# A change to a kernel

A Trainium2 kernel in raw Bass for eight cores. Each change is traced through the code before it is run; then its result is given, and at the end why.

## The inputs

From the reference program:

~~~python
D_MODEL = 1024
BATCH = 8
SEQ = 4096
DEPTH = 4
N_META = 16
N_A_LAYERS = DEPTH // 2
N_B_LAYERS = DEPTH - N_A_LAYERS
RET_HEADS = 4
RET_QK_DIM = D_MODEL // RET_HEADS
RET_V_DIM = 2 * D_MODEL // RET_HEADS
RET_CHUNK = 128
RET_PROJ = 2 * RET_HEADS * RET_QK_DIM + 2 * RET_HEADS * RET_V_DIM
SWA_HEADS = 16
SWA_KV_HEADS = 4
SWA_GROUP = SWA_HEADS // SWA_KV_HEADS
SWA_HEAD_DIM = 64
SWA_WINDOW = 128
FFN_HIDDEN = -(-8 * D_MODEL // (3 * 256)) * 256
RMS_EPS = 1e-6
GN_EPS = 1e-6
kernel_name = "retnet_yoco_swa_sink_alibi_meta_trunk"
def setup_inputs(seed: int = 0) -> dict:
    key = jax.random.key(seed)
    ks = jax.random.split(key, 14)
    resid_scale = (2.0 * DEPTH) ** -0.5
    def nrm(k, shape, fan_in, scale=1.0):
        return jax.random.normal(k, shape, jnp.float32) * (scale * fan_in ** -0.5)
    def gain(k, shape):
        return 1.0 + 0.02 * jax.random.normal(k, shape, jnp.float32)
    return {
        "x": jax.random.normal(ks[0], (BATCH, SEQ, D_MODEL), jnp.float32),
        "meta_tokens": jax.random.normal(ks[1], (N_META, D_MODEL), jnp.float32),
        "mix_norm": gain(ks[2], (DEPTH, D_MODEL)),
        "ffn_norm": gain(ks[3], (DEPTH, D_MODEL)),
        "ret_w_in": nrm(ks[4], (N_A_LAYERS, D_MODEL, RET_PROJ), D_MODEL),
        "ret_w_out": nrm(ks[5], (N_A_LAYERS, RET_HEADS * RET_V_DIM, D_MODEL), RET_HEADS * RET_V_DIM, resid_scale),
        "kv_norm": gain(ks[6], (D_MODEL,)),
        "kv_w": nrm(ks[7], (D_MODEL, 2 * SWA_KV_HEADS * SWA_HEAD_DIM), D_MODEL),
        "swa_w_q": nrm(ks[8], (N_B_LAYERS, D_MODEL, SWA_HEADS * SWA_HEAD_DIM), D_MODEL),
        "swa_w_o": nrm(ks[9], (N_B_LAYERS, SWA_HEADS * SWA_HEAD_DIM, D_MODEL), SWA_HEADS * SWA_HEAD_DIM, resid_scale),
        "swa_sinks": 0.5 * jax.random.normal(ks[10], (N_B_LAYERS, SWA_HEADS), jnp.float32),
        "ffn_w_in": nrm(ks[11], (DEPTH, D_MODEL, 2 * FFN_HIDDEN), D_MODEL),
        "ffn_w_out": nrm(ks[12], (DEPTH, FFN_HIDDEN, D_MODEL), FFN_HIDDEN, resid_scale),
        "final_norm": gain(ks[13], (D_MODEL,)),
    }
~~~

## The kernel

This version passes the check below. Parts that the changes do not touch are left out, as marked.

~~~python
import contextlib
import numpy as np
import concourse.bass as bass
import concourse.mybir as mybir
from concourse.bass_utils import run_bass_kernel_spmd
F32 = mybir.dt.float32
BF16 = mybir.dt.bfloat16
AF = mybir.ActivationFunctionType
ALU = mybir.AluOpType
AX = mybir.AxisListType
D = 1024
SEQ = 4096
NMETA = 16
RH, DK, DV = 4, 256, 512
FH = 2816
NFC = FH // 128
NGRP = 8
RMS_EPS = 1e-6
GN_EPS = 1e-6
BIG = 1.0e30
SLAB = 4096
def slab_plan():
    plan = []
    for l in range(2):
        for h in range(4):
            for w in ("qk", "v", "g"):
                plan.append((("ret", l, w, h), 4096))
        for s in range(4):
            plan.append((("ret", l, "o", s), 4096))
        for s in range(11):
            plan.append((("ffn", l, "in", s), 4096))
        for s in range(8):
            plan.append((("ffn", l, "out", s), NFC * 128))
    for s in range(2):
        plan.append((("kv", 0, "k", s), 2048))
    plan.append((("kv", 0, "v", 0), 2048))
    for l in range(2, 4):
        for s in range(4):
            plan.append((("swa", l, "q", s), 2048))
        for s in range(4):
            plan.append((("swa", l, "o", s), 2048))
        for s in range(11):
            plan.append((("ffn", l, "in", s), 4096))
        for s in range(8):
            plan.append((("ffn", l, "out", s), NFC * 128))
    return plan
PLAN = slab_plan()
SID = {k: i for i, (k, n) in enumerate(PLAN)}
SCOLS = [n for k, n in PLAN]
NSLAB = len(PLAN)
def _b_in(W, cols_list):
    K = W.shape[0] // 128
    out = np.zeros((128, SLAB), np.float32)
    o4 = out[:, : len(cols_list) * K * 128].reshape(128, len(cols_list), K, 128)
    Wr = W.reshape(K, 128, W.shape[1])
    for jj, cols in enumerate(cols_list):
        o4[:, jj] = Wr[:, :, cols].transpose(1, 0, 2)
    return out
def _a_in(W, col0, ncols):
    K = W.shape[0] // 128
    out = np.zeros((128, SLAB), np.float32)
    o3 = out[:, : K * ncols].reshape(128, K, ncols)
    o3[:] = W.reshape(K, 128, W.shape[1])[:, :, col0:col0 + ncols].transpose(1, 0, 2)
    return out
def _b_out(W, dchunks):
    NF = W.shape[0] // 128
    out = np.zeros((128, SLAB), np.float32)
    o4 = out[:, : len(dchunks) * NF * 128].reshape(128, len(dchunks), NF, 128)
    Wr = W.reshape(NF, 128, W.shape[1])
    for ii, dc in enumerate(dchunks):
        o4[:, ii] = Wr[:, :, dc * 128:(dc + 1) * 128].transpose(1, 0, 2)
    return out
def build_slabs(ret_w_in, ret_w_out, kv_w, swa_w_q, swa_w_o, ffn_w_in, ffn_w_out):
    wsl = np.zeros((NSLAB, 128, SLAB), np.float32)
    ar = np.arange(128)
    a64 = np.arange(64)
    for i, (key, n) in enumerate(PLAN):
        kind, l, what, s = key
        if kind == "ret":
            Wi = ret_w_in[l]
            if what == "qk":
# ... lines 82 to 87 left out
            else:
                wsl[i] = _b_out(ret_w_out[l], [2 * s, 2 * s + 1])
        elif kind == "ffn":
            if what == "in":
                cl = []
                for pp in range(2):
                    j = 2 * s + pp
                    cl.append(j * 128 + ar)
                    cl.append(FH + j * 128 + ar)
                wsl[i] = _b_in(ffn_w_in[l], cl)
            else:
# ... lines 99 to 111 left out
C_IDENT = 0
C_XS = 128
C_KS = C_XS + 512
C_MASK = C_KS + 512
C_NDM = C_MASK + 128
C_GCOL = C_NDM + 16
C_SINK = C_GCOL + 80
NCS = C_SINK + 32
C_NDW = NCS
NCW = C_NDW + 272
def ret_consts():
    hh = np.arange(RH, dtype=np.float32)
    lg = np.log1p(-np.exp2(-5.0 - hh)).astype(np.float32)
    return lg
# ... lines 126 to 152 left out
CELL = 64
class Space:
    def __init__(self, nbytes, cell=CELL):
        self.cell = cell
        n = (nbytes + cell - 1) // cell
        self.lw = [None] * n
        self.rd = [None] * n
def _dsz(dt):
    return 2 if dt == BF16 else 4
def cells_of(ap, CELL=CELL):
# ... lines 163 to 166 left out
    free = list(dims[1:])
    if not free:
        runs = [(off, 1)]
    else:
# ... lines 171 to 181 left out
        for st, ct in outer:
            if st == 0:
                continue
            starts = [s + k * st for s in starts for k in range(ct)]
            if len(starts) > 512:
                break
        if len(starts) > 512:
            lo = off
            hi = off + sum(st * (ct - 1) for st, ct in free) + 1
            runs = [(lo, hi - lo)]
        else:
            runs = [(s, blen) for s in starts]
    cells = set()
    for s, ln in runs:
        b0 = s * dsz
# ... lines 197 to 199 left out
def hpush(h, x):
    h.append(x)
    i = len(h) - 1
    while i:
        j = (i - 1) >> 1
        if h[j] <= x:
            break
        h[i] = h[j]
        i = j
    h[i] = x
def hpop(h):
    top = h[0]
    x = h.pop()
    n = len(h)
    if n:
        i = 0
        while True:
            j = 2 * i + 1
            if j >= n:
                break
            if j + 1 < n and h[j + 1] < h[j]:
                j += 1
            if h[j] >= x:
# ... lines 223 to 227 left out
class Op:
    __slots__ = ("eng", "fn", "deps", "who", "inc", "embed", "dur", "prio", "lag", "waits", "end", "start")
class Prog:
    ENGS = ("PE", "ACT", "DVE", "POOL", "SP")
    LAT = {"PE": 0.23, "ACT": 0.12, "DVE": 0.12, "POOL": 0.14, "SP": 0.0}
    def __init__(self, nc, sb_bytes):
        self.nc = nc
        self.ops = []
        self.sp = {"SB": Space(sb_bytes), "PSUM": Space(16384, 2048)}
        self.dram = {}
        self.streams = {k: [] for k in self.ENGS}
        self.cnt = {}
        self.bonus = 0
        self.ninstr = 0
    def _space(self, ap):
        s = str(ap.space)
        return self.sp["PSUM" if "PSUM" in s else "SB"]
    def emit(self, eng, fn, reads=(), writes=(), dr=(), dw=(), chan=None, embed=False, dur=0.1, lag=None):
        n = len(self.ops)
        deps = set()
        racc = []
        wacc = []
        for ap in reads:
            sp = self._space(ap)
            cs = cells_of(ap, sp.cell)
            racc.append((sp, cs))
            lwl = sp.lw
            for c in cs:
                if lwl[c] is not None:
                    deps.add(lwl[c])
        for ap in writes:
            sp = self._space(ap)
            cs = cells_of(ap, sp.cell)
            wacc.append((sp, cs))
            lwl = sp.lw
            rdl = sp.rd
            for c in cs:
                if lwl[c] is not None:
                    deps.add(lwl[c])
                if rdl[c]:
                    deps.update(rdl[c])
        for k in dr:
            st = self.dram.get(k)
            if st and st["lw"] is not None:
                deps.add(st["lw"])
        for k in dw:
            st = self.dram.get(k)
            if st:
                if st["lw"] is not None:
                    deps.add(st["lw"])
                deps.update(st["rd"])
        for sp, cs in racc:
            rdl = sp.rd
            for c in cs:
# ... lines 282 to 284 left out
                else:
                    rd.add(n)
        for sp, cs in wacc:
            lwl = sp.lw
            rdl = sp.rd
            for c in cs:
                lwl[c] = n
                rdl[c] = None
        for k in dr:
            self.dram.setdefault(k, {"lw": None, "rd": set()})["rd"].add(n)
        for k in dw:
            self.dram[k] = {"lw": n, "rd": set()}
        deps.discard(n)
        op = Op()
        op.eng = eng
        op.fn = fn
        op.deps = deps
        op.who = chan if chan is not None else eng
        op.inc = 16 if chan is not None else 1
        op.embed = embed
        op.dur = dur
        op.lag = self.LAT[eng] if lag is None else lag
        op.prio = n - self.bonus
        self.ops.append(op)
        return n
    def schedule(self):
        ops = self.ops
        N = len(ops)
        succ = [[] for _ in range(N)]
        left = [0] * N
        for i, op in enumerate(ops):
            left[i] = len(op.deps)
            for d in op.deps:
                succ[d].append(i)
        ready = [0.0] * N
        pend = {e: [] for e in self.ENGS}
# ... lines 321 to 327 left out
        for _ in range(N):
            best = None
            for e in self.ENGS:
                if avail[e]:
                    t = free[e]
                elif pend[e]:
                    t = max(free[e], pend[e][0][0])
                else:
                    continue
# ... lines 337 to 340 left out
            av = avail[e]
            while pe and pe[0][0] <= t:
                r, p, i = hpop(pe)
                hpush(av, (p, i))
# ... lines 345 to 347 left out
            if op.inc == 16:
                free[e] = t + 0.06
                s = max(t, dma_free)
                dma_free = s + op.dur
                end = dma_free + 2.0 + op.lag
# ... lines 353 to 355 left out
            op.end = end
            order.append(i)
            for j in succ[i]:
                o2 = ops[j]
# ... lines 360 to 365 left out
        self.order = order
        self.makespan = max(o.end for o in ops)
        pos = [None] * N
        cnt = self.cnt
        waited = {k: {} for k in self.ENGS}
        know = {}
        for i in order:
            op = ops[i]
            eng = op.eng
            need = {}
            for d in op.deps:
                p, v = pos[d]
                if p == eng and eng == "PE":
                    continue
                if need.get(p, 0) < v:
# ... lines 381 to 383 left out
            for p, v in sorted(need.items(), key=lambda kv: -know_size(know, kv)):
                if wd.get(p, 0) >= v:
                    continue
                wd[p] = v
                waits.append((p, v))
                kn = know.get((p, v))
                if kn:
# ... lines 391 to 396 left out
            know[(op.who, val)] = dict(wd)
            self.streams[eng].append((op.fn, waits, op.who, op.inc, op.embed))
            self.ninstr += 1 + len(waits)
    def replay(self, eng, e, sems):
        for fn, waits, who, inc, embed in self.streams[eng]:
            ws = list(waits)
            first = ws.pop() if (embed and ws) else None
            for p, v in ws:
                e.wait_ge(sems[p], v)
            ins = fn(e)
            if first is not None:
                ins._wait_ge(sems[first[0]], first[1])
            ins.then_inc(sems[who], inc)
def know_size(know, kv):
    return sum(know.get(kv, {}).values())
class Ring:
    def __init__(self, name, off, size, nchan):
        self.name, self.off, self.size, self.nchan = name, off, size, nchan
        self.pos = 0
        self.k = 0
    def take(self, n):
        if self.pos + n > self.size:
            self.pos = 0
        o = self.off + self.pos
        self.pos += n
        c = self.k % self.nchan
        self.k += 1
        return o, c
def build_program():
    nc = bass.Bass("TRN2", target_bir_lowering=False)
    x_d = nc.dram_tensor("x", [SEQ, D], F32, kind="ExternalInput").ap()
    meta_d = nc.dram_tensor("meta", [NMETA, D], F32, kind="ExternalInput").ap()
    wsl_d = nc.dram_tensor("wsl", [NSLAB, 128, SLAB], F32, kind="ExternalInput").ap()
    cst_d = nc.dram_tensor("cst", [128, NCW], F32, kind="ExternalInput").ap()
    out_d = nc.dram_tensor("out", [SEQ, D], F32, kind="ExternalOutput").ap()
    wsc_d = nc.dram_tensor("wsc", [NSLAB, 128, SLAB], BF16, kind="Internal").ap()
    std_d = nc.dram_tensor("std", [8, 128, 1024], F32, kind="Internal").ap()
    hsp_d = nc.dram_tensor("hsp", [2, 128, 4608], F32, kind="Internal").ap()
    class _A:
        off = 0
    def alloc(nbytes):
        o = (_A.off + 63) // 64 * 64
        _A.off = o + nbytes
        return o
# ... lines 441 to 467 left out
    SB_BYTES = _A.off
    assert SB_BYTES <= 212800, SB_BYTES
    es = contextlib.ExitStack()
    with es:
        ar_t = es.enter_context(nc.sbuf_tensor("arena", [128, SB_BYTES // 4], F32))
        ps_t = es.enter_context(nc.psum_tensor("psarena", [128, 8, 512], F32))
        AR = ar_t[:, :]
        ARB = AR.bitcast(BF16)
        PSF = ps_t[:, :, :].rearrange("p a b -> p (a b)")
        PSB = PSF.bitcast(BF16)
        def f32v(off, n):
            return AR[:, off // 4: off // 4 + n]
        def b16v(off, n):
            return ARB[:, off // 2: off // 2 + n]
        def psf(bank, boff, n):
            s = bank * 512 + boff // 4
            return PSF[:, s:s + n]
        def psb(bank, boff, n):
            s = bank * 1024 + boff // 2
            return PSB[:, s:s + n]
        P = Prog(nc, SB_BYTES + 64)
# ... lines 489 to 500 left out
        epsr = f32v(o_misc + 4, 1)
        xin = [f32v(o_gT + i * 4096, 1024) for i in range(2)]
        ost = [f32v(o_gT + 8192 + i * 4096, 1024) for i in range(2)]
        tt2 = [f32v(o_t + i * 2048, 512) for i in range(2)]
# ... lines 505 to 511 left out
        p_sb = [b16v(o_sm + 2304 + i * 576, 273) for i in range(3)]
        pT = [b16v(o_sm + 4032 + i * 768, 384) for i in range(3)]
        otok = b16v(o_sm + 6336, 1024)
        qT = [b16v(o_q + i * 1024, 512) for i in range(8)]
        class Part:
            pass
        def kvset(okb, ovt):
            s = Part()
            s.okb, s.ovt = okb, ovt
            s.KB = [b16v(okb + k * 1312, 656) for k in range(4)]
            s.Vt = [b16v(ovt + i * 512, 256) for i in range(6)]
            return s
        kv0 = kvset(o_KB, o_Vt)
        kv1 = kvset(o_Sf, o_Sf + 5248)
        Vbd = b16v(o_Vbd, 1024)
        pm4 = [b16v(o_pm4 + i * 128, 64) for i in range(2)]
        sm_i = [0]
        def small(n=1):
            i = sm_i[0]
            sm_i[0] = (i + 1) % 32
            return f32v(o_small + i * 64, n)
        rs16 = [f32v(o_small + (32 + i) * 64, 16) for i in range(2)]
        inv16 = [f32v(o_small + (34 + i) * 64, 16) for i in range(2)]
        h01 = [f32v(o_h01 + dc * W2 * 4, W2) for dc in range(8)]
        h01r = f32v(o_h01, 8 * W2).rearrange("p (d t) -> p d t", d=8)
        rstd01 = f32v(o_rstd, W2)
        xn01 = [b16v(o_xn + dc * W2 * 2, W2) for dc in range(8)]
        xnA = [x[:, 0:512] for x in xn01]
        xnB = [x[:, 512:1024] for x in xn01]
        sqA = [b16v(o_sqA + i * 1024, 512) for i in range(2)]
        sqB = [b16v(o_sqB + i * 1024, 512) for i in range(2)]
        hidA = [b16v(o_RF + i * 1024, 512) for i in range(22)]
        slots = []
        for s in range(3):
            p = Part()
            if s < 2:
                c0 = 16 + s * 512
                p.h = [x[:, c0:c0 + 512] for x in h01]
                p.hr = h01r[:, :, c0:c0 + 512]
                p.rstd = rstd01[:, c0:c0 + 512]
            else:
                p.h = [f32v(o_h2 + dc * 2048, 512) for dc in range(8)]
                p.hr = f32v(o_h2, 4096).rearrange("p (d t) -> p d t", d=8)
                p.rstd = f32v(o_rstd2, 512)
            p.pieces = [(0, 512)]
            slots.append(p)
        hd = Part()
        hd.h = h01
        hd.rstd = rstd01
        hd.pieces = [(0, 400), (400, 784), (784, 1040)]
        mt = Part()
        mt.h = [x[:, 0:16] for x in h01]
        mt.rstd = rstd01[:, 0:16]
        mt.pieces = [(0, 16)]
        xnp = [b16v(o_q + dc * 128, 64) for dc in range(8)]
        def nfree(ap):
            n = 1
            for st, ct in ap.ap[1:]:
                n *= ct
            return n
        def mm(out, lhsT, rhs, start, stop, skip=False):
            n = nfree(rhs)
            dur = max(n * 0.000417 + 0.003, 0.064)
            if skip:
                P.emit("PE", lambda e: e.matmul(out, lhsT=lhsT, rhs=rhs, start=start, stop=stop,
                                                skip_group_check=True), reads=[lhsT, rhs], writes=[out], dur=dur)
            else:
                P.emit("PE", lambda e: e.matmul(out, lhsT=lhsT, rhs=rhs, start=start, stop=stop),
                       reads=[lhsT, rhs], writes=[out], dur=dur)
        def tr(out, in_, ident):
            dur = 0.07 if in_.dtype == BF16 else 0.22
            P.emit("PE", lambda e: e.transpose(out, in_, ident), reads=[in_, ident], writes=[out], dur=dur)
        def act(out, in_, func, bias=None, scale=None, accum=None):
            rd = [in_]
            kw = {}
            dur = 0.17 + nfree(in_) * 0.00083
            if bias is not None:
                kw["bias"] = bias
                if not isinstance(bias, (int, float)):
                    rd.append(bias)
                    dur += 0.08
            if scale is not None:
                kw["scale"] = scale
                if not isinstance(scale, (int, float)):
                    rd.append(scale)
                    dur += 0.08
            wr = [out]
            if accum is not None:
                kw["accum_out"] = accum
                wr.append(accum)
                dur += 0.19
            P.emit("ACT", lambda e: e.activation(out, in_, func, **kw), reads=rd, writes=wr, embed=(accum is None),
                   dur=dur)
        def edur(eng, out, in0, two):
            n = nfree(out)
            if eng == "POOL":
                return 0.17 + n * 0.0019
            if out.dtype == BF16 and in0.dtype == BF16 and not two:
                return 0.16 + n * 0.00048
            return 0.12 + n * 0.0011
        def tt(eng, out, in0, in1, op):
            P.emit(eng, lambda e: e.tensor_tensor(out, in0, in1, op), reads=[in0, in1], writes=[out], embed=True,
                   dur=edur(eng, out, in0, True))
        def ts(eng, out, in0, s1, s2, op0, op1=None):
            rd = [in0] + [s for s in (s1, s2) if s is not None and not isinstance(s, (int, float))]
            dur = edur(eng, out, in0, False)
            if op1 is None:
                P.emit(eng, lambda e: e.tensor_scalar(out, in0, s1, None, op0), reads=rd, writes=[out], embed=True,
                       dur=dur)
            else:
                P.emit(eng, lambda e: e.tensor_scalar(out, in0, s1, s2, op0, op1), reads=rd, writes=[out], embed=True,
                       dur=dur)
        def stt(out, in0, scalar, in1, op0, op1):
            rd = [in0, in1] + ([] if isinstance(scalar, (int, float)) else [scalar])
            P.emit("DVE", lambda e: e.scalar_tensor_tensor(out, in0, scalar, in1, op0, op1), reads=rd, writes=[out],
                   embed=True, dur=edur("DVE", out, in0, True))
        def cp(eng, out, in_):
            if eng == "ACT":
                P.emit("ACT", lambda e: e.copy(out, in_), reads=[in_], writes=[out], embed=True,
                       dur=0.17 + nfree(in_) * 0.00083)
            else:
                P.emit(eng, lambda e: e.tensor_copy(out, in_), reads=[in_], writes=[out], embed=True,
                       dur=edur(eng, out, in_, False))
        def mset(eng, ap, val):
            P.emit(eng, lambda e: e.memset(ap, val), writes=[ap], dur=0.1 + nfree(ap) * 0.0009)
        def dma(eng, out, in_, chan, reads=(), writes=(), dr=(), dw=(), dur=2.0, extra=0.0):
            P.emit(eng, lambda e: e.dma_start(out=out, in_=in_), reads=reads, writes=writes, dr=dr, dw=dw, chan=chan,
                   dur=dur, lag=extra)
        ringM = Ring("m", o_ringM, 32768, 8)
        ringS = Ring("s", o_ringS, 8192, 6)
        converted = set()
        def ring_load(ring, key):
            sid = SID[key]
            n = SCOLS[sid]
            off, c = ring.take(2 * n)
            dst = b16v(off, n)
            if sid not in converted:
                converted.add(sid)
                dma("POOL", dst, wsl_d[sid][:, :n], "%sP%d" % (ring.name, c), writes=[dst], dur=n * 6.4 / 4096)
                dma("SP", wsc_d[sid][:, :n], dst, "%sW%d" % (ring.name, c), reads=[dst], dw=[("wsc", sid)],
                    dur=n * 3.2 / 4096)
            else:
                dma("SP", dst, wsc_d[sid][:, :n], "%sL%d" % (ring.name, c), writes=[dst], dr=[("wsc", sid)],
                    dur=n * 3.6 / 4096)
            return dst
        dma("SP", cst, cst_d[:, 0:NCS], "cst", writes=[cst])
        for i in range(2):
            dma("SP", ndw[i], cst_d[:, C_NDW:C_NDW + 272], "ndw%d" % i, writes=[ndw[i]])
        cp("DVE", ident_b, ident_f)
        mset("DVE", ones_b, 1.0)
        mset("DVE", negh, -0.5)
        mset("DVE", epsr, RMS_EPS)
        lg = ret_consts()
        gC = [float(np.exp(np.float32(lg[h]) * np.float32(128.0))) for h in range(4)]
        gM = [float(np.exp(np.float32(lg[h]) * np.float32(16.0))) for h in range(4)]
        slopes = [float(2.0 ** (-8.0 * (h + 1) / 16.0)) for h in range(16)]
        def stats_chunk(p, sq, dc, pc, bank):
            a, b = pc
            sb = sq[dc % 2][:, 0:b - a]
            act(sb, p.h[dc][:, a:b], AF.Square)
            mm(psf(bank, 0, b - a), ones_b, sb, dc == 0, dc == 7)
            if dc == 7:
                act(p.rstd[:, a:b], psf(bank, 0, b - a), AF.Ln, bias=epsr, scale=1.0 / D)
                act(p.rstd[:, a:b], p.rstd[:, a:b], AF.Exp, scale=-0.5)
        def norm(p, gi, out_list):
            for a, b in p.pieces:
                for dc in range(8):
                    stt(out_list[dc][:, a:b], p.h[dc][:, a:b], gcol[:, gi * 8 + dc:gi * 8 + dc + 1], p.rstd[:, a:b],
                        ALU.mult, ALU.mult)
        def resid(p, sq, i, pc, ps, bank):
            a, b = pc
            P.bonus = 4000
            tt("DVE", p.h[i][:, a:b], p.h[i][:, a:b], ps, ALU.add)
            stats_chunk(p, sq, i, pc, bank)
            P.bonus = 0
        class Rot:
            def __init__(self, banks):
                self.b, self.i = banks, 0
            def __call__(self):
                v = self.b[self.i % len(self.b)]
                self.i += 1
                return v
        t_i = [0]
        def ttile():
            t_i[0] += 1
            return tt2[t_i[0] % 2]
        def load_x(g, p, bufs, rot, eng):
            t0 = (g - 1) * 512
            for c in range(4):
                k = c % len(bufs)
                xi = bufs[k]
                dma(eng, xi, x_d[t0 + c * 128:t0 + (c + 1) * 128, :], "xin%d" % (g * 4 + c & 7), writes=[xi], dur=1.8,
                    extra=0.0 if eng == "SP" else 6.0)
                for half in range(2):
                    b = rot()
                    for q in range(4):
                        dc = half * 4 + q
                        tr(psf(b, q * 512, 128), xi[:, dc * 128:(dc + 1) * 128], ident_f)
                    cp("ACT" if half else "DVE", p.hr[:, half * 4:half * 4 + 4, c * 128:(c + 1) * 128],
                       psf(b, 0, 512).rearrange("p (d t) -> p d t", d=4))
        def load_meta(bank):
            xi = xin[1][0:16, :]
            dma("SP", xi, meta_d[:, :], "xinm", writes=[xi], dur=1.0)
            for dc in range(8):
                tr(psf(bank, dc * 64, 16), xi[:, dc * 128:(dc + 1) * 128], ident_f[0:16, 0:16])
            cp("DVE", h01r[:, :, 0:16], psf(bank, 0, 128).rearrange("p (d t) -> p d t", d=8))
        dR = Rot([0, 1, 2])
        scan_i = [0]
        def retbufs(oqk, ov, osg, ogT, nset, W, nch, omv=None, omg=None):
            r = Part()
            r.qk = [[b16v(oqk + s * 4 * W * 2 + i * W * 2, W) for i in range(4)] for s in range(nset)]
            r.v = [[b16v(ov + (s * nch + i) * 1024, 512) for i in range(nch)] for s in range(nset)]
            r.sg = [[b16v(osg + (s * nch + i) * 1024, 512) for i in range(nch)] for s in range(nset)]
            r.gT = [b16v(ogT + i * W * 2, W) for i in range(16)]
            r.gTr = b16v(ogT, 16 * W).rearrange("p (e t) -> p e t", e=16)
            if omv is not None:
                r.vm = b16v(omv, 512)[0:16, :]
                r.sgm = b16v(omg, 512)[0:16, :]
            return r
        rbA = retbufs(o_RF, o_RF + 8192, o_RF + 16384, o_gT, 2, 512, 4)
        x0 = o_RF
        rbH = retbufs(x0, x0 + 16640, x0 + 16640 + 16384, x0 + 51456, 2, W2, 8,
                      x0 + 16640 + 32768, x0 + 16640 + 33792)
        assert x0 + 51456 + 16 * W2 * 2 <= SB_BYTES
        hidH = [b16v(o_RF + i * W2 * 2, W2) for i in range(22)]
        def scan_out(i, m, o_ps, sgt, gts):
            st6 = small(6)
            mv = small(2)
            rs = small(1)
            nmr = small(1)
            P.emit("DVE", lambda e: e.bn_stats(st6[0:m, :], o_ps), reads=[o_ps], writes=[st6], embed=True, dur=0.69)
            P.emit("DVE", lambda e: e.bn_aggr(mv[0:m, :], st6[0:m, :]), reads=[st6], writes=[mv], embed=True, dur=0.18)
            ts("POOL", rs[0:m, :], mv[0:m, 1:2], GN_EPS, 4.0, ALU.add, ALU.mult)
            tt("POOL", rs[0:m, :], rs[0:m, :], negh[0:m, :], ALU.pow)
            ts("POOL", nmr[0:m, :], mv[0:m, 0:1], rs[0:m, :], -1.0, ALU.mult, ALU.mult)
            ob = onb[i % 2][0:m, :]
            gt = gated[i % 2][0:m, :]
            act(ob, o_ps, AF.Identity, bias=nmr[0:m, :], scale=rs[0:m, :])
            tt("POOL", gt, ob, sgt, ALU.mult)
            for ec in range(4):
                tr(psb(7, ec * 2 * m, m), gt[:, ec * 128:(ec + 1) * 128], ident_b[0:m, 0:m])
            cp("DVE", gts, psb(7, 0, 4 * m).rearrange("p (e t) -> p e t", e=4))
        def retention(l, p, xn, rb, chunks, meta, first, last, banks):
            norm(p, l, xn)
            def scan(h):
                pr = h % 2
                sidx = l * 4 + h
                S2 = Sf[pr]
                psS = PSF[:, 5 * 512:7 * 512]
                qk = rb.qk[pr]
                if meta:
                    i = scan_i[0]
                    scan_i[0] += 1
                    par = i % 2
                    for dck in range(2):
                        mm(psf(3, 0, 16)[0:16, :], qk[2 + dck][:, 0:16], qk[dck][:, 0:16], dck == 0, dck == 1)
                    for dck in range(2):
                        tr(psb(3, 1024 + dck * 256, 128)[0:16, :], qk[2 + dck][:, 0:16], ident_b)
                    tt("DVE", smT[par][0:16, 0:16], psf(3, 0, 16)[0:16, :], maskT[0:16, 0:16], ALU.mult)
                    ts("DVE", kz[par][0:16, :], psb(3, 1024, 256)[0:16, :], gM[h], None, ALU.mult)
                    o_ps = psf(4, 0, 512)[0:16, :]
                    mm(o_ps, smT[par][0:16, 0:16], rb.vm, True, True)
                    for dck in range(2):
                        mm(psf(5 + dck, 0, 512), kz[par][0:16, dck * 128:(dck + 1) * 128], rb.vm, True, True)
                    cp("DVE", S2, psS)
                    scan_out(i, 16, o_ps, rb.sgm, rb.gTr[:, h * 4:h * 4 + 4, 0:16])
                elif not first:
                    dma("ACT", S2, std_d[sidx], "sfl%d" % pr, writes=[S2], dr=[("std", sidx)], dur=1.8)
                sb_i = h * 4
                cp("ACT", Sbf[sb_i % 2], S2)
                nchk = len(chunks)
                for c in range(nchk):
                    i = scan_i[0]
                    scan_i[0] += 1
                    par = i % 2
                    cc = slice(chunks[c], chunks[c] + 128)
                    q2 = [qk[0][:, cc], qk[1][:, cc]]
                    k2 = [qk[2][:, cc], qk[3][:, cc]]
                    sc = psf(3, 0, 128)
                    for dck in range(2):
                        mm(sc, k2[dck], q2[dck], dck == 0, dck == 1)
                    for dck in range(2):
                        tr(psb(3, 1024 + dck * 256, 128), k2[dck], ident_b)
                    tt("DVE", smT[par], sc, maskT, ALU.mult)
                    ts("DVE", kz[par], psb(3, 1024, 256), gC[h], None, ALU.mult)
                    o_ps = psf(4, 0, 512)
                    sb = Sbf[(sb_i + c) % 2]
                    vc = rb.v[pr][c]
                    mm(o_ps, smT[par], vc, True, False)
                    mm(o_ps, q2[0], sb[:, 0:512], False, False)
                    mm(o_ps, q2[1], sb[:, 512:1024], False, True)
                    if c < nchk - 1 or not last:
                        for dck in range(2):
                            mm(psf(5 + dck, 0, 512), kz[par][:, dck * 128:(dck + 1) * 128], vc, True, True)
                        stt(S2, S2, gC[h], psS, ALU.mult, ALU.add)
                        if c < nchk - 1:
                            cp("ACT", Sbf[(sb_i + c + 1) % 2], S2)
                        else:
                            dma("ACT", std_d[sidx], S2, "sfs%d" % pr, reads=[S2], dw=[("std", sidx)], dur=1.8)
                    scan_out(i, 128, o_ps, rb.sg[pr][c], rb.gTr[:, h * 4:h * 4 + 4, cc])
            for h in range(4):
                pr = h % 2
                slab = ring_load(ringM, ("ret", l, "qk", h)).rearrange("p (j k c) -> p j k c", j=4, k=8)
                for jj in range(4):
                    sc = (xs if jj < 2 else ks)[h]
                    for a, b in p.pieces:
                        ps = psf(dR(), 0, b - a)
                        for kc in range(8):
                            mm(ps, slab[:, jj, kc, :], xn[kc][:, a:b], kc == 0, kc == 7)
                        m = 16 if (meta and a == 0) else 0
                        if m:
                            tt("DVE", rb.qk[pr][jj][:, 0:16], ps[:, 0:16], sc[:, 0:16], ALU.mult)
                        nc_ = (b - a - m) // 128
                        tt("DVE", rb.qk[pr][jj][:, a + m:b].rearrange("p (c t) -> p c t", c=nc_),
                           ps[:, m:b - a].rearrange("p (c t) -> p c t", c=nc_),
                           sc.unsqueeze(1).to_broadcast([128, nc_, 128]), ALU.mult)
                slab = ring_load(ringM, ("ret", l, "v", h)).rearrange("p (k c) -> p k c", k=8)
                toks = ([(0, 16, rb.vm, rb.sgm)] if meta else []) + \
                    [(c0, 128, rb.v[pr][c], rb.sg[pr][c]) for c, c0 in enumerate(chunks)]
                for c0, m, vt, sgt in toks:
                    ps = psf(dR(), 0, 512)[0:m, :]
                    for kc in range(8):
                        mm(ps, xn[kc][:, c0:c0 + m], slab[:, kc, :], kc == 0, kc == 7)
                    cp("ACT", vt, ps)
                slab = ring_load(ringM, ("ret", l, "g", h)).rearrange("p (k c) -> p k c", k=8)
                for c0, m, vt, sgt in toks:
                    ps = psf(dR(), 0, 512)[0:m, :]
# ... lines 839 to 841 left out
                    act(t, ps, AF.Tanh, scale=0.5)
                    stt(sgt, t, 1.0, ps, ALU.add, ALU.mult)
                P.bonus = 600
                scan(h)
                P.bonus = 0
            for s in range(4):
                slab = ring_load(ringM, ("ret", l, "o", s)).rearrange("p (i e c) -> p i e c", i=2, e=16)
                for ii in range(2):
                    i = s * 2 + ii
                    for (a, b), bank in zip(p.pieces, banks):
# ... lines 852 to 854 left out
                        resid(p, sqA, i, (a, b), ps, bank)
        def ffn(l, p, xn, hid, sq, banks):
            dF = Rot([0, 1, 2, 3])
            norm(p, 4 + l, xn)
            for s in range(11):
                slab = ring_load(ringM, ("ffn", l, "in", s)).rearrange("p (j k c) -> p j k c", j=4, k=8)
                for pp in range(2):
                    j = 2 * s + pp
                    for a, b in p.pieces:
# ... lines 864 to 871 left out
                        act(t, pg, AF.Tanh, scale=0.5)
                        stt(t, t, 1.0, pg, ALU.add, ALU.mult)
                        stt(hid[j][:, a:b], t, 0.5, pu, ALU.mult, ALU.mult)
                        P.bonus = 0
            dO = Rot([0, 1, 2])
            for i in range(8):
                slab = ring_load(ringM, ("ffn", l, "out", i)).rearrange("p (f c) -> p f c", f=NFC)
                for (a, b), bank in zip(p.pieces, banks):
                    ps = psf(dO(), 0, b - a)
# ... lines 881 to 883 left out
        def kvproj(g, p, kv, prev):
            rot = Rot([4, 5, 6, 7])
            if g == 1:
                for k in range(4):
                    mset("POOL", kv.KB[k], 0.0)
                mset("POOL", b16v(kv.ovt, 6 * 256), 0.0)
                mset("POOL", Vbd, 0.0)
                mset("POOL", b16v(o_q, 8 * 64), 0.0)
                norm(mt, 8, [x[:, 48:64] for x in xnp])
            else:
                for k in range(4):
                    cp("POOL", kv.KB[k][:, 16:144], prev.KB[k][:, 528:656])
                    if prev is not kv:
                        cp("POOL", kv.KB[k][:, 0:16], prev.KB[k][:, 0:16])
                cp("POOL", kv.Vt[1], prev.Vt[5])
            norm(p, 8, xnB)
            for s in range(2):
# ... lines 901 to 913 left out
            if g == 1:
                for h4 in range(4):
                    M = 16 * h4 + 16
                    ps = psf(rot(), 0, 256)
                    for kc in range(8):
                        mm(ps[0:M, :], xnp[kc][:, 64 - M:64], slab[:, kc, :], kc == 0, kc == 7)
                    dst = Vbd.rearrange("p (k f) -> p k f", k=4)[0:M, :, h4 * 64:(h4 + 1) * 64]
                    cp("ACT", dst, ps[0:M, :].rearrange("p (k d) -> p k d", k=4))
            for c in range(4):
                ps = psf(rot(), 0, 256)
# ... lines 924 to 927 left out
        def swa(l, g, p, kv):
# ... lines 929 to 940 left out
            for n in range(4):
# ... lines 942 to 944 left out
                if nb == 0:
                    mset("POOL", ndw[0][:, 16:144], -BIG)
                elif nb == 2:
                    cp("POOL", ndw[0][:, 16:144], ndw[1][:, 16:144])
                ts("POOL", ndw[bp][:, 0:16], ndm0, float(-128 * nb), None, ALU.add)
                for h in range(16):
                    i = at_i[0]
# ... lines 952 to 958 left out
                    mm(sps[:, 16:272], qT[j][pl, qc], KB[kvh][pl, 16 + n * 128:16 + n * 128 + 256], True, True)
                    cp("POOL", s_sb[s2][:, 272:273], sinks[:, b * 16 + h:b * 16 + h + 1])
                    stt(s_sb[s2][:, 0:272], ndw[bp], slopes[h], sps, ALU.mult, ALU.add)
                    negm = small(1)
                    rsum = rs16[bp][:, h:h + 1]
                    P.emit("DVE", lambda e, o=negm, a=s_sb[s2]: e.tensor_reduce(o, a, AX.X, ALU.max, negate=True),
                           reads=[s_sb[s2]], writes=[negm], embed=True, dur=0.44)
                    act(p_sb[k3], s_sb[s2], AF.Exp, bias=negm, scale=1.0, accum=rsum)
                    cp("POOL", pm4[kvh % 2][:, (h % 4) * 16:(h % 4) * 16 + 16], p_sb[k3][:, 0:16])
                    tr(psb(6, 256, 128), p_sb[k3][:, 16:144], ident_b)
                    tr(psb(6, 512, 128), p_sb[k3][:, 144:272], ident_b)
# ... lines 970 to 979 left out
                    if h % 8 == 7:
                        hb = h // 8
                        iv = inv16[bp][:, hb * 8:hb * 8 + 8]
                        P.emit("DVE", lambda e, o=iv, a=rs16[bp][:, hb * 8:hb * 8 + 8]: e.reciprocal(o, a),
                               reads=[rs16[bp]], writes=[inv16[bp]], embed=True, dur=0.2)
                        tt("DVE", otok[:, hb * 512:(hb + 1) * 512].rearrange("p (h d) -> p h d", h=8),
                           psf(7, 0, 512).rearrange("p (h d) -> p h d", h=8),
                           iv.unsqueeze(2).to_broadcast([128, 8, 64]), ALU.mult)
                for jq in range(2):
                    for jj in range(4):
                        jx = jq * 4 + jj
                        tr(psb(6, jj * 256, 128), otok[:, jx * 128:(jx + 1) * 128], ident_b)
                    dst = b16v(o_q + jq * 4 * 1024, 4 * 512).rearrange("p (e t) -> p e t", e=4)[:, :, qc]
                    cp("DVE", dst, psb(6, 0, 512).rearrange("p (e t) -> p e t", e=4))
            rot = Rot([4, 5, 6])
            for s in range(4):
# ... lines 996 to 1002 left out
        def final(g, p):
            t0 = (g - 1) * 512
            norm(p, 9, p.h)
            rot = Rot([4, 5, 6, 7])
            for c in range(4):
                o4 = ost[c % 2]
                for half in range(2):
# ... lines 1010 to 1013 left out
                    cp("ACT" if half else "DVE", o4[:, half * 512:(half + 1) * 512], psf(b, 0, 512))
                dma("SP", out_d[t0 + c * 128:t0 + (c + 1) * 128, :], o4, "ost%d" % (c % 2), reads=[o4], dur=1.8)
        def spill(g, p):
            k = g % 2
            dma("ACT", hsp_d[k][:, 0:4096].rearrange("p (d t) -> p d t", d=8), p.hr, "hs0", reads=p.h, dw=[("h", k)],
                dur=6.2)
            dma("ACT", hsp_d[k][:, 4096:4608], p.rstd, "hs1", reads=[p.rstd], dw=[("r", k)], dur=0.9)
        def unspill(g, p):
            k = g % 2
            dma("ACT", p.hr, hsp_d[k][:, 0:4096].rearrange("p (d t) -> p d t", d=8), "hl0", writes=p.h, dr=[("h", k)],
                dur=6.2)
            dma("ACT", p.rstd, hsp_d[k][:, 4096:4608], "hl1", writes=[p.rstd], dr=[("r", k)], dur=0.9)
        hin = [f32v(o_gT + 8192 + i * 4096, 1024) for i in range(8)]
        load_meta(7)
        rotH = Rot([0, 1, 2, 3])
        load_x(1, slots[0], hin[0:4], rotH, "SP")
        load_x(2, slots[1], hin[4:8], rotH, "SP")
        for pc, bank in zip(hd.pieces, (4, 5, 6)):
            for dc in range(8):
# ... lines 1033 to 1035 left out
        for l in range(2):
            retention(l, hd, xn01, rbH, hchunks, True, True, False, (4, 5, 6))
            if l == 1:
                load_x(3, slots[2], [f32v(o_q + i * 4096, 1024) for i in range(2)], Rot([7]), "SP")
            ffn(l, hd, xn01, hidH, sqA, (4, 5, 6))
            if l == 1:
                for dc in range(8):
# ... lines 1043 to 1045 left out
        for g in range(3, NGRP + 1):
# ... lines 1047 to 1050 left out
            swa(2, g - 2, pb, kv0)
            ffn(0, pa, xnA, hidA, sqA, (3,))
            ffn(2, pb, xnB, hidA, sqB, (3,))
            retention(1, pa, xnA, rbA, achunks, False, False, lastg, (3,))
            swa(3, g - 2, pb, kv0)
            if lastg:
                unspill(g - 1, pc_)
            else:
                load_x(g + 1, pc_, xin, Rot([4, 5]), "ACT")
                for dc in range(8):
                    stats_chunk(pc_, sqB, dc, (0, 512), 6)
            ffn(1, pa, xnA, hidA, sqA, (3,))
            if not lastg:
                spill(g, pa)
                unspill(g - 1, pa)
                ffn(3, pb, xnB, hidA, sqB, (3,))
                final(g - 2, pb)
                a, b, c = c, a, b
        kvproj(7, pc_, kv0, kv0)
        swa(2, 7, pc_, kv0)
        ffn(3, pb, xnA, hidA, sqA, (3,))
        final(6, pb)
        kvproj(8, pa, kv1, kv0)
        swa(2, 8, pa, kv1)
        ffn(2, pc_, xnA, hidA, sqA, (3,))
        swa(3, 7, pc_, kv0)
        ffn(2, pa, xnA, hidA, sqA, (3,))
        swa(3, 8, pa, kv1)
        ffn(3, pc_, xnA, hidA, sqA, (3,))
        final(7, pc_)
        ffn(3, pa, xnA, hidA, sqA, (3,))
        final(8, pa)
        P.schedule()
        names = set(P.cnt.keys())
        sems = {}
        for nm in sorted(names):
            sems[nm] = es.enter_context(nc.semaphore("s_" + nm))
# ... lines 1088 to 1090 left out
        def _(e):
            P.replay("SP", e, sems)
            for nm, v in final_waits:
                e.wait_ge(sems[nm], v)
        @block.tensor
        def _(e):
            P.replay("PE", e, sems)
        @block.scalar
        def _(e):
            P.replay("ACT", e, sems)
        @block.vector
        def _(e):
            P.replay("DVE", e, sems)
        @block.gpsimd
        def _(e):
            P.replay("POOL", e, sems)
    return nc, P
def make_in_maps(inputs):
    wsl = build_slabs(np.asarray(inputs["ret_w_in"], np.float32), np.asarray(inputs["ret_w_out"], np.float32),
                      np.asarray(inputs["kv_w"], np.float32), np.asarray(inputs["swa_w_q"], np.float32),
                      np.asarray(inputs["swa_w_o"], np.float32), np.asarray(inputs["ffn_w_in"], np.float32),
                      np.asarray(inputs["ffn_w_out"], np.float32))
    cst = build_consts(np.asarray(inputs["mix_norm"], np.float32), np.asarray(inputs["ffn_norm"], np.float32),
                       np.asarray(inputs["kv_norm"], np.float32), np.asarray(inputs["final_norm"], np.float32),
                       np.asarray(inputs["swa_sinks"], np.float32))
    x = np.asarray(inputs["x"], np.float32)
    meta = np.ascontiguousarray(np.asarray(inputs["meta_tokens"], np.float32))
    return [{"x": np.ascontiguousarray(x[b]), "meta": meta, "wsl": wsl, "cst": cst} for b in range(x.shape[0])]
def kernel(**inputs):
    in_maps = make_in_maps(inputs)
    nc, _ = build_program()
    res = run_bass_kernel_spmd(nc, in_maps, core_ids=list(range(8)))
    return np.stack([np.asarray(r["out"], np.float32) for r in res.results], axis=0)
~~~

## The check

Each version is built for the chip and then run in the instruction-level simulator with its race detector on. The run must end, and the outputs must be finite and agree with the reference within bounds. A version can fail by a data race, a semaphore race, a deadlock, NaN or inf, wrong values, a read of memory that it has not written, or a refusal by the build. The simulator fills memory that was never written with NaN and refuses most reads of bytes that still belong to an earlier tile.

## Change 1, to the kernel above

~~~diff
--- before.py
+++ after.py
@@ -639,20 +639,37 @@
                    dur=dur, lag=extra)
         ringM = Ring("m", o_ringM, 32768, 8)
         ringS = Ring("s", o_ringS, 8192, 6)
-        converted = set()
+        ld_i = [0]
+        cv_k = [0]
+        cv_q = []
+        head_slabs = [i for i, (k, n) in enumerate(PLAN) if k[0] in ("ret", "ffn") and k[1] < 2]
+        rest_slabs = [i for i, (k, n) in enumerate(PLAN) if not (k[0] in ("ret", "ffn") and k[1] < 2)]
+        AHEAD = 6
+        nh, nr = len(head_slabs), len(rest_slabs)
+        done = 0
+        for i in range(nh):
+            cv_q.append((head_slabs[i], max((i - 1) // 2, i - AHEAD, 0)))
+            while done < (i + 1 - AHEAD) * nr // (nh - AHEAD):
+                cv_q.append((rest_slabs[done], max(0, i - AHEAD)))
+                done += 1
+        assert done == nr
+        def convert(sid, k, deps):
+            n = SCOLS[sid]
+            dma("POOL", wsc_d[sid][:, :n], wsl_d[sid][:, :n], "cv%d" % k, dr=deps, dw=[("wsc", sid)],
+                dur=n * 6.4 / 4096)
         def ring_load(ring, key):
             sid = SID[key]
             n = SCOLS[sid]
             off, c = ring.take(2 * n)
+            while cv_q and cv_q[0][1] <= ld_i[0]:
+                s0, at = cv_q.pop(0)
+                ch = head_slabs.index(s0) % 16 if s0 in head_slabs else 16 + rest_slabs.index(s0)
+                convert(s0, ch, [("ld", at - 1)] if at > 0 else ([("xl", 7)] if cv_k[0] else []))
+                cv_k[0] += 1
             dst = b16v(off, n)
-            if sid not in converted:
-                converted.add(sid)
-                dma("POOL", dst, wsl_d[sid][:, :n], "%sP%d" % (ring.name, c), writes=[dst], dur=n * 6.4 / 4096)
-                dma("SP", wsc_d[sid][:, :n], dst, "%sW%d" % (ring.name, c), reads=[dst], dw=[("wsc", sid)],
-                    dur=n * 3.2 / 4096)
-            else:
-                dma("SP", dst, wsc_d[sid][:, :n], "%sL%d" % (ring.name, c), writes=[dst], dr=[("wsc", sid)],
-                    dur=n * 3.6 / 4096)
+            dma("SP", dst, wsc_d[sid][:, :n], "%sL%d" % (ring.name, c), writes=[dst], dr=[("wsc", sid)],
+                dw=[("ld", ld_i[0])], dur=n * 3.6 / 4096)
+            ld_i[0] += 1
             return dst
         dma("SP", cst, cst_d[:, 0:NCS], "cst", writes=[cst])
         for i in range(2):
@@ -700,7 +717,8 @@
             for c in range(4):
                 k = c % len(bufs)
                 xi = bufs[k]
-                dma(eng, xi, x_d[t0 + c * 128:t0 + (c + 1) * 128, :], "xin%d" % (g * 4 + c & 7), writes=[xi], dur=1.8,
+                dma(eng, xi, x_d[t0 + c * 128:t0 + (c + 1) * 128, :], "xin%d" % (g * 4 + c & 7), writes=[xi],
+                    dw=[("xl", (g - 1) * 4 + c)], dur=1.8,
                     extra=0.0 if eng == "SP" else 6.0)
                 for half in range(2):
                     b = rot()
~~~

### Trace

1. The diff, hunk by hunk.
 - Hunk 1a replaces `converted` by the counters `ld_i`, `cv_k`, the queue `cv_q`, and the lists `head_slabs` and `rest_slabs`.
 - Hunk 1b adds `convert`, a POOL DMA from `wsl_d` (F32, DRAM) to `wsc_d` (BF16, DRAM) on semaphore `cv%d`. It touches no SBUF.
 - Hunk 1c rewrites `ring_load`. Due conversions are popped, then every slab is loaded by SP from `wsc_d` on `mL*` or `sL*`, with a DRAM key `("ld", n)`. The `P` and `W` channels go.
 - Hunk 2 adds a key `("xl", (g-1)*4+c)` to each x load.

2. The queue is counted first.
 - Layers 0 and 1 each have 12 + 4 + 11 + 8 = 35 slabs, so nh = 70.
 - The rest is 3 for kv plus 2 × (4+4+11+8) = 54, so nr = 57.
 - The rest quota is `(i + 1 - AHEAD) * nr // (nh - AHEAD)`, which is (i-5)*57//64. It is negative or zero up to i=6, 1 at i=7, and 64*57//64 = 57 at i=69. `assert done == nr` holds.
 - Head entries carry at = 0,0,0,1,1,2,2,3,3,4,4,5,6,7 for i = 0..13, then i-6, ending at 63.
 - A rest entry after head i carries max(0, i-6), never above the `at` of the head entry before it. It is therefore popped together with that entry, and nothing in the FIFO is held back past its due trip.

3. Is every slab converted, in program order, before its first load?
 - Head loads follow `retention` (qk, v, g for each h, then o) and `ffn` (in, out) for l = 0 then 1. That is PLAN order, so load n is head slab n for n = 0..69.
 - Conversion i is popped at the first load number at or above at(i), and at(i) <= i.
 - Trip 0 pops heads 0, 1, 2. Trip 1 pops 3 and 4. Trip 2 pops 5 and 6. Trip 3 pops 7, its rest entry 0, and then 8 with any rest entry behind it.
 - Trip 63 pops the final head and the last rest entry. Loads from number 70 on use any slab, and all 127 are emitted by then.
 - Each load has `dr=[("wsc", sid)]` and each conversion has `dw=[("wsc", sid)]`, so `deps.add(st["lw"])` gives the read-after-write edge. No load reads unwritten `wsc`; columns past n are neither written nor read.

4. Could a dependency key be missing, so that `self.dram.get(k)` returns nothing?
 - A conversion popped with at > 0 names `("ld", at-1)`, and at <= ld_i means that load was emitted earlier.
 - With at = 0, conversion 0 has no dependency, while 1 and 2 name `("xl", 7)`. That is g=2, c=3: (2-1)*4+3 = 7. Both `load_x` calls precede the first `retention`, so the key exists.
 - Even a missing key would only drop pacing, not the `wsc` edge. The `ld` and `xl` keys are each written once, so they add no other ordering.

5. Does POOL now wait in a cycle? A conversion waits for load at-1, which is an earlier op. All dependencies point to smaller n, and `schedule` emits all engine streams from one `order`. Most of `schedule` is printed, with parts left out. Edges built through `left` and `succ` give a topological order, and every in-order queue follows that single order. The earliest unfinished op can always go, so no deadlock arises from the added waits.

6. Head conversions share semaphores: `ch = head_slabs.index(s0) % 16`. Can conversion i+16 add to cv before conversion i has landed?
 - The Trainium skill's DMA page warns that two DMAs in flight on one semaphore can satisfy a wait through mixed increments, so this must be excluded.
 - Conversion 16 has at = 10 and waits for load 9. In general i+16 has at = i+10 and waits for load i+9.
 - The head slots of `ringM` are 8192 bytes or, for ffn out, 5632, in 32768 bytes, so four or five slabs fit. Load 9 overwrites the slot of slab 5 and must wait for the matmuls that read slab 5.
 - Those matmuls write PSUM banks given by `dR` (0,1,2), or by `dF` and `dO` in the ffn. Each bank write depends on that bank's earlier users, since the PSUM cell is 2048 bytes. Every slab makes at least three output groups, enough to go round `dR`. Matmuls of slab 5 thus come after those of slab 0.
 - Slab 0's matmuls wait for load 0, and load 0 waits for conversion 0. Hence conversion 0 is complete, and SP has passed its wait on cv0, before conversion 16 is issued.
 - For i+16 = 69: load 62 overwrites a slab near 57, whose matmuls follow those of slab 53. This again closes. Rest slabs have a private semaphore each, 16 to 72.

7. The `mL` channels now carry the head loads too, with load n and n+8 on one semaphore. Load n+8 waits for the readers of a slab four or five earlier, near n+3 or n+4, and by the bank chain these follow the matmuls of n. Load n is complete by then. The new POOL waits on `mL` ask for a multiple of 16; load n's full 16 precedes any increment from n+8, so only one set of increments meets the wait. A late POOL merely sees a higher value.

8. `sL` now serves first loads as well. `ringS` holds 8192 bytes, two 4096-byte slabs, and its writes go through the same `writes=[dst]` tracking. The lines of `kvproj` and `swa` that call `ring_load` are left out; the order that their loads need is the one later loads already had under the old code. No edge was removed that a surviving load used: the old `W` write only read `dst` and fed `wsc`, both replaced.

9. Is the operand legal? The new DMA goes DRAM to DRAM with F32 to BF16. The Trainium skill's DMA page ties a cast to GpSimd issue, and `convert` uses "POOL". Both sides are [128, n] with a contiguous last dimension and equal element counts. The rounding is the same cast as before, only at another destination, so the values do not change. For the software ring, the hang page warns of descriptor overflow on the Pool queue. These are long runs of 128 rows, not many short ones, and pacing lets only a handful be outstanding; the Trainium skill does not give a count at which such rows overflow.

10. Are there enough semaphores? Printed names give 73 cv + 8 mL + 6 sL + cst + 2 ndw + 8 xin + xinm + 2 sfl + 2 sfs + 2 ost + 4 spill + 5 engines = 114, against 256 in hardware. The old P and W names vanish from `P.cnt`, from which `sems` is built. The lines forming `final_waits` are left out and are not judged.

11. DRAM overlap: each `wsc_d[sid]` is written exactly once and read only after that. `wsl_d` is only read. SBUF footprint is unchanged.

12. Weighing: queue coverage, key existence, ordering and operand legality all close. The riskiest new access is the sharing of `cv0..15` by conversions i and i+16. It is closed by `max((i - 1) // 2, i - AHEAD, 0)` with `[("ld", at - 1)]`, which puts i+16 behind load i+9. What remains is the builder's treatment of the DRAM-to-DRAM cast, where nothing printed argues against it. The forecast is that the version passes.

Verdict before the run: it passes the check (chance of passing: 86 in 100).

### Result

The version passed the check.

## Why change 1 passed

A near version failed with a semaphore race:

~~~text
SemaphoreRace: Pool (I-67646) increments semaphore 107:s_cv2 from 16 to 32 and is not ordered after SP (I-62)'s wait for it >= 16, which can be met by Pool (I-67638) (incremented it to 16) and also by this update: on hardware the wait may pass after either.
~~~

From that version to this one:

~~~diff
--- before.py
+++ after.py
@@ -656,5 +656,5 @@
         def convert(sid, k, deps):
             n = SCOLS[sid]
-            dma("POOL", wsc_d[sid][:, :n], wsl_d[sid][:, :n], "cv%d" % (k % 8), dr=deps, dw=[("wsc", sid)],
+            dma("POOL", wsc_d[sid][:, :n], wsl_d[sid][:, :n], "cv%d" % k, dr=deps, dw=[("wsc", sid)],
                 dur=n * 6.4 / 4096)
         def ring_load(ring, key):
@@ -664,5 +664,6 @@
             while cv_q and cv_q[0][1] <= ld_i[0]:
                 s0, at = cv_q.pop(0)
-                convert(s0, cv_k[0], [("ld", at - 1)] if at > 0 else ([("xl", 7)] if cv_k[0] else []))
+                ch = head_slabs.index(s0) % 16 if s0 in head_slabs else 16 + rest_slabs.index(s0)
+                convert(s0, ch, [("ld", at - 1)] if at > 0 else ([("xl", 7)] if cv_k[0] else []))
                 cv_k[0] += 1
             dst = b16v(off, n)
~~~

The likeliest break is two conversions on one semaphore. In the near version the name was `"cv%d" % (k % 8)`, with k counting every conversion. Heads 0 to 7 take k = 0 to 7, rest slab 0 takes 8, head 8 takes 9 and rest slab 1 takes 10, so k = 2 and k = 10 share `cv2`. Rest slab 1 carries `max(0, i - AHEAD)` = 2 and waits only for load 1. Load 2 is the one that waits for k = 2. Head 7 also waits for load 2 and is emitted before k = 10, but `schedule` fills the POOL stream by readiness and not by emission, so k = 10 can go ahead of it and nothing holds k = 10 back until that wait has passed or k = 2 has landed. That fits the message: Pool I-67646 takes `s_cv2` from 16 to 32, unordered with the wait of SP I-62 (likely load 2).

Here `ch = head_slabs.index(s0) % 16 if s0 in head_slabs else 16 + rest_slabs.index(s0)` gives each rest slab its own semaphore. Heads i and i+16 share one, but head i+16 waits for load i+9, which stands behind load i's wait through the ring slot and PSUM banks.

The rule behind the message: an increment must be ordered after any wait that it could also meet, or after the increments that the wait counted. The DMA page gives the chip's side: two DMAs in flight on one semaphore mix their increments.

The trace in hindsight. Step 6 decided it: it closes the shared `cv` semaphores.

Step 2 is false: "nothing in the FIFO is held back past its due trip". Rest slab 0 is due at trip 1 and rest slab 1 at trip 2; both pop at trip 3, behind heads 7 and 8. This is harmless here; rest slab 1 is the conversion that made the second increment of `cv2` in the near version.

Step 7 holds: "A late POOL merely sees a higher value". The increment of load n+8 is ordered after that of load n, which the wait counted, so it is no race.

Step 4 understates the keys: a missing `ld` key would drop more than pacing, since step 6 needs that edge to keep head i+16 behind load i's wait. Step 10 counts one name too many: in the printed code SP issues only DMAs with a channel, so no "SP" name reaches `P.cnt` and the total is 113, still far below 256.

Steps 5, 6 and 8 lean partly on left-out lines of `schedule`, `ffn`, `kvproj` and `swa`. The pass settles the build's doubt over the cast DMA; descriptor overflow on a chip is not run.

To carry over. When a change paces DMAs and reuses their completion semaphores, find for each reuse the wait on the earlier increment, and check that the later DMA's own dependency lies behind that wait or behind the earlier increment, counting interleaved queue entries too.
